# A change to a kernel

A Trainium2 kernel in Tile. Each change is traced through the code before it is run; then its result is given, and at the end why.

## The inputs

From the reference program:

~~~python
D_MODEL = 1024
BATCH = 1
SEQ = 512
DEPTH = 2
CHUNK = 64
Q_BLOCK = 128
N_MIXERS = 2
N_RET_LAYERS = (DEPTH + 1) // 2
N_DIFF_LAYERS = DEPTH // 2
MIX_WIDTH = D_MODEL
MEM_LEN = 256
MEM_HEADS = 4
MEM_HEAD_DIM = 64
MEM_WIDTH = MEM_HEADS * MEM_HEAD_DIM
MAIN_WIDTH = MIX_WIDTH - MEM_WIDTH
RET_HEADS = 6
RET_V_DIM = MAIN_WIDTH // RET_HEADS
RET_QK_DIM = RET_V_DIM // 2
DIFF_HEADS = 6
DIFF_HEAD_DIM = MAIN_WIDTH // (2 * DIFF_HEADS)
DIFF_V_DIM = 2 * DIFF_HEAD_DIM
IN_WIDTH = 3 * MAIN_WIDTH + MEM_WIDTH
FFN_DIM = -(-8 * D_MODEL // (3 * 256)) * 256
EPS = 1e-6
kernel_name = 'hybrid_retention_diffattn_block'
_drawn_inputs = setup_inputs
def setup_inputs(seed: int = 0) -> dict:
    key = jax.random.key(seed)
    ks = jax.random.split(key, 24)
    n = jax.random.normal
    f = jnp.float32
    def gain(k, shape):
        return 1.0 + 0.02 * n(k, shape, f)
    return {
        'x': n(ks[0], (BATCH, SEQ, D_MODEL), f),
        'mem': n(ks[1], (BATCH, MEM_LEN, D_MODEL), f),
        'attn_norm_w': gain(ks[2], (DEPTH, D_MODEL)),
        'w_in': n(ks[3], (DEPTH, D_MODEL, IN_WIDTH), f) * D_MODEL ** -0.5,
        'w_out': n(ks[4], (DEPTH, MIX_WIDTH, D_MODEL), f) * MIX_WIDTH ** -0.5,
        'mem_norm_w': gain(ks[5], (D_MODEL,)),
        'w_mem_kv': n(ks[6], (DEPTH, D_MODEL, 2 * MEM_WIDTH), f) * D_MODEL ** -0.5,
        'mem_q_norm_w': gain(ks[7], (DEPTH, MEM_HEAD_DIM)),
        'mem_k_norm_w': gain(ks[8], (DEPTH, MEM_HEAD_DIM)),
        'ret_gn_w': gain(ks[9], (N_RET_LAYERS, RET_HEADS, RET_V_DIM)),
        'diff_q_norm_w': gain(ks[10], (N_DIFF_LAYERS, DIFF_HEAD_DIM)),
        'diff_k_norm_w': gain(ks[11], (N_DIFF_LAYERS, DIFF_HEAD_DIM)),
        'diff_lambda_q1': 0.1 * n(ks[12], (N_DIFF_LAYERS, DIFF_HEAD_DIM), f),
        'diff_lambda_k1': 0.1 * n(ks[13], (N_DIFF_LAYERS, DIFF_HEAD_DIM), f),
        'diff_lambda_q2': 0.1 * n(ks[14], (N_DIFF_LAYERS, DIFF_HEAD_DIM), f),
        'diff_lambda_k2': 0.1 * n(ks[15], (N_DIFF_LAYERS, DIFF_HEAD_DIM), f),
        'diff_subln_w': gain(ks[16], (N_DIFF_LAYERS, DIFF_V_DIM)),
        'ffn_norm_w': gain(ks[17], (DEPTH, D_MODEL)),
        'w_gate_up': n(ks[18], (DEPTH, D_MODEL, 2 * FFN_DIM), f) * D_MODEL ** -0.5,
        'w_down': n(ks[19], (DEPTH, FFN_DIM, D_MODEL), f) * FFN_DIM ** -0.5,
    }
def setup_inputs(seed=0):
    import zlib
    import numpy as np
    out = dict(_drawn_inputs(seed))
    spreads = {}
    factors = {'mem_norm_w': 8.0,
     'mem_q_norm_w': 8.0,
     'mem_k_norm_w': 8.0,
     'ret_gn_w': 4.634,
     'diff_q_norm_w': 5.833,
     'diff_k_norm_w': 6.27,
     'diff_lambda_q2': 200.0,
     'diff_subln_w': 109.597,
     'ffn_norm_w': 2.803,
     'diff_lambda_q1': 2.959}
    for name, (base, spread) in spreads.items():
        noise = np.random.default_rng([zlib.crc32(name.encode()), seed]).standard_normal(out[name].shape)
        drawn = base * np.exp(spread * noise) if base else spread * noise
        out[name] = __import__('jax').numpy.asarray(drawn.astype(out[name].dtype))
    for name, factor in factors.items():
        out[name] = (out[name] * factor).astype(out[name].dtype)
    return out
~~~

## The kernel

This version passes the check below. Parts that the changes do not touch are left out, as marked.

~~~python
import heapq
import math
from contextlib import ExitStack
import numpy as np
import concourse.bass as bass
import concourse.tile as tile
from concourse import mybir
from concourse._compat import with_exitstack
from concourse.masks import make_identity
F32 = mybir.dt.float32
F32R = mybir.dt.float32r
AF = mybir.ActivationFunctionType
ALU = mybir.AluOpType
AX = mybir.AxisListType
P = 128
D = 1024
T = 512
M = 256
KT = D // P
TT = T // P
DEPTH = 2
H = 6
HM = 4
DH = 64
MAIN = 768
FFN = 2816
NF = FFN // P
EPS = 1e-6
LAM_INIT = 0.8 - 0.6 * math.exp(-0.3)
SUBS = ((0, 8), (8, 16), (16, 22))
CW = 1024
C_ATT, C_FFN, C_MEM = 0, 16, 32
C_MQ, C_MK, C_GN, C_DQ, C_DK, C_SUB, C_LAM = 40, 42, 44, 50, 51, 52, 53
NPAR = C_LAM + 4 * DH
def in_blocks(layer):
    r = lambda a, n: list(range(a, a + n))
    if layer == 0:
        out = [("v1", r(1280, 256) + r(2304, 256)), ("v0", r(768, 512))]
        for p in range(3):
            out += [(f"q{p}", r(p * P, P)), (f"k{p}", r(384 + p * P, P))]
        out += [(f"g{h}", r(1536 + h * P, P)) for h in range(H)]
    else:
        q0, q1, q2 = [(f"qk{p}", r(p * 256, 256) + r(768 + p * 256, 256)) for p in range(3)]
        v0, v1, qc = ("v0", r(1536, 512)), ("v1", r(2048, 256)), ("qc", r(2304, 256))
        out = [q0, v0, qc, q1, q2, v1]
    return out
KV_AT = (2, 0)
# ... lines 48 to 67 left out
SPECS = chunk_specs()
INDEX = {s[0]: i for i, s in enumerate(SPECS)}
DELAY = {("pe", "act"): 0.20, ("pe", "dve"): 0.20, ("act", "pe"): 0.23, ("act", "dve"): 0.14,
         ("act", "pool"): 0.17, ("dve", "pe"): 0.20, ("dve", "act"): 0.13, ("dve", "pool"): 0.16,
         ("pool", "pe"): 0.20, ("pool", "dve"): 0.06, ("pool", "act"): 0.08}
EARLY = 0.3
def region(ap):
    step = ap.ap[0][0]
    lo = ap.offset % step
    return ap.tensor.name, lo, lo + 1 + sum(s * (n - 1) for s, n in ap.ap[1:])
def free_size(ap):
    n = 1
    for d in ap.shape[1:]:
        n *= d
    return n
class Weave:
    def __init__(self):
        self.n, self.q = 0, []
        self.clock = {"pe": 0.0, "dve": 0.0, "act": 0.0, "pool": 0.0, "dma": 0.0}
        self.written = {}
        self.floor = self.last = self.cur = 0.0
    @property
    def t(self):
        return self.clock["pe"]
    def add(self, gen, delay=0.0):
        heapq.heappush(self.q, (self.t + delay, self.n, gen))
        self.n += 1
    def run(self, engine, us, outs, ins):
        start = max(self.clock[engine], self.floor)
        for ap in ins + outs:
# ... lines 98 to 106 left out
        self.last = end
        self.cur = max(self.cur, end + 0.2)
    def backlog(self):
        return max(self.clock["dve"], self.clock["act"]) - self.t
    def step(self):
        due, _, gen = heapq.heappop(self.q)
        self.clock["pe"] = max(self.t, due - EARLY)
        self.cur = 0.0
        try:
            delay = next(gen)
        except StopIteration:
            return
        due = max(self.t, self.cur) if delay is None else self.t + delay
        heapq.heappush(self.q, (due, self.n, gen))
        self.n += 1
    def pump(self):
        while self.q and self.q[0][0] <= self.t + EARLY:
            self.step()
    def until(self, cond):
        for _ in range(100000):
            if cond():
                return
            self.step()
        raise RuntimeError("the side streams wait for each other")
class Engine:
    def __init__(self, weave, name, engine):
        self.weave, self.name, self.engine = weave, name, engine
    def __getattr__(self, op):
        call = getattr(self.engine, op)
        def go(out, *args, **kw):
            named = [v for k, v in kw.items() if isinstance(v, bass.AP) and k != "accum_out"]
            ins = [v for v in args if isinstance(v, bass.AP)] + named
            outs = [out] + [v for k, v in kw.items() if k == "accum_out"]
            n = free_size(ins[0] if op == "tensor_reduce" else out)
            if self.name == "pe":
                us = max(0.107, n * 0.000417) * (1 if ins[0].dtype == F32R or op == "transpose" else 4)
            elif self.name == "act":
                us = 0.09 + 0.00084 * n + 0.19 * ("accum_out" in kw)
            elif self.name == "pool":
                us = 0.3 + 0.165 * n if kw.get("op") == ALU.pow else 0.17 + 0.0021 * n
            elif self.name == "dma":
                us = n * P * 4 / 360e3
            else:
                us = 0.07 + 0.00104 * n + 0.06 * any(free_size(v) == 1 and n > 1 for v in ins[1:])
            if self.name == "dma":
                self.weave.clock["dma"] = max(self.weave.clock["dma"], self.weave.t)
            self.weave.run(self.name, us, outs, ins)
            return call(out, *args, **kw)
        return go
@with_exitstack
def body(ctx: ExitStack, tc: tile.TileContext, x_d, mem_d, w_d, par_d, dec_d, ali_d, out_d):
    nc = tc.nc
    const = ctx.enter_context(tc.tile_pool(name="const", bufs=1))
    sb = ctx.enter_context(tc.tile_pool(name="sb", bufs=1))
    ps = ctx.enter_context(tc.tile_pool(name="ps", bufs=1, space=bass.MemoryType.PSUM))
    W = Weave()
    V, A, G = Engine(W, "dve", nc.vector), Engine(W, "act", nc.scalar), Engine(W, "pool", nc.gpsimd)
    TE, DMA = Engine(W, "pe", nc.tensor), Engine(W, "dma", nc.sync)
    uid = [0]
    def nm(s):
        uid[0] += 1
        return f"{s}_{uid[0]}"
    def page(tag, shape, bufs, dt=F32):
        return sb.tile(shape, dt, tag=tag, name=nm(tag), bufs=bufs)
    CAP = {"wk": 12, "qk": 16, "zo": 6, "tab": 3, "ps": 8, "acc": 4, "o": 2}
    free = dict(CAP)
    banks = [0.0] * CAP["ps"]
    def need(tag, n, also=None):
        W.until(lambda: free[tag] >= n and (also is None or free[also] >= n))
        for z in (tag, also) if also else (tag,):
            free[z] -= n
    def take(**tags):
        while any(free[tag] < n for tag, n in tags.items()):
            yield 0.5
        for tag, n in tags.items():
            free[tag] -= n
    def give(tag, n):
        free[tag] += n
        if tag == "ps":
            for _ in range(n):
                heapq.heappush(banks, W.last)
    def wk(shape, dt=F32):
        return page("wk", shape, CAP["wk"] + 1, dt)
    def qk(shape, dt=F32R):
        return page("qk", shape, CAP["qk"], dt)
    def zo(shape, dt=F32):
        return page("zo", shape, CAP["zo"], dt)
    def tab(shape):
        return page("tab", shape, 3)
    def small(n):
        return page("sm", [P, n], 34)
    def bank():
        b = ps.tile([P, 512], F32, tag="ps", name=nm("ps"), bufs=CAP["ps"])
        W.written[region(b[:, :])[0]] = [(0, 512, heapq.heappop(banks), "dve")]
        return b
    def acc():
        need("ps", 1, "acc")
        return bank()
    def f(ap):
        return ap.bitcast(F32)
    ident = const.tile([P, P], F32, name="ident")
    make_identity(nc, ident)
    ones = const.tile([P, P], F32, name="ones")
    nc.vector.memset(ones, 1.0)
    mhalf = const.tile([P, 16], F32, name="mhalf")
    nc.vector.memset(mhalf, -0.5)
    mvH = const.tile([P, 2, HM, P], F32R, name="mvH")
    mvL = const.tile([P, 2, HM, P], F32R, name="mvL")
    nc.gpsimd.memset(f(mvH), 0.0)
    nc.gpsimd.memset(f(mvL), 0.0)
    mkH = const.tile([P, 2, M], F32R, name="mkH")
    mkL = const.tile([P, 2, M], F32R, name="mkL")
    xT = [const.tile([P, T], F32, name=f"xT{k}") for k in range(KT)]
    par = const.tile([P, NPAR], F32, name="par")
    der = const.tile([P, 8], F32, name="der")
    def col(c):
        return par[:, c:c + 1]
    def mm3(out, a, b, start, stop):
        (aH, aL), (bH, bL) = a, b
        TE.matmul(out, lhsT=aH, rhs=bH, start=start, stop=False)
        TE.matmul(out, lhsT=aH, rhs=bL, start=False, stop=False)
        TE.matmul(out, lhsT=aL, rhs=bH, start=False, stop=stop)
    def transpose(out, src):
        TE.transpose(out, src, ident)
    def split_h(dH, src, scale=None):
        if scale is None:
            A.activation(dH, src, AF.Copy)
        else:
            A.activation(dH, src, AF.Copy, scale=scale)
    def split_l(dH, dL, src, scale=None):
        if scale is None:
            V.tensor_tensor(dL, src, f(dH), op=ALU.subtract)
        else:
            V.scalar_tensor_tensor(dL, src, scale, f(dH), op0=ALU.mult, op1=ALU.subtract)
    def split(dH, dL, src, scale=None):
        split_h(dH, src, scale)
        split_l(dH, dL, src, scale)
    def split_later(*parts):
        for dH, _, *src in parts:
            split_h(dH, *src)
        yield
        for p in parts:
            split_l(*p)
    def power(dst, src, n):
        G.tensor_tensor(dst, src, mhalf[:, :n], op=ALU.pow)
    loaded, staged = {}, {}
    def stage_load(i):
        if i in loaded or i >= len(SPECS):
            return
        n = SPECS[i][4] * len(SPECS[i][5])
        raw = page("wr", [P, CW], 3)
        parts = 2 if i < 4 else 1
        cuts = [slice(j * n // parts, (j + 1) * n // parts) for j in range(parts)]
        for s in cuts:
            DMA.dma_start(raw[:, s], w_d[i][:, s])
        loaded[i] = raw, cuts, n
    def stage(i):
        if i in staged or i >= len(SPECS):
            return
        stage_load(i)
        raw, cuts, n = loaded[i]
        W.floor = W.t
        wH = page("wh", [P, CW], 3, F32R)
        wL = page("wl", [P, CW], 3, F32R)
        for s in cuts:
            split_h(wH[:, s], raw[:, s])
            if SPECS[i][0][0] == "in" and SPECS[i][0][1] == 1:
                G.tensor_tensor(wL[:, s], raw[:, s], f(wH[:, s]), op=ALU.subtract)
            else:
                split_l(wH[:, s], wL[:, s], raw[:, s])
        W.floor = 0.0
        staged[i] = [t[:, :n].rearrange("p (k n) -> p k n", k=SPECS[i][4]) for t in (wH, wL)]
    def chunk(*key, ahead=2):
        i = INDEX[key]
        for j in range(ahead + 1 if i > 3 else 1):
            stage(i + j)
        top = max(staged)
        for j in range(top + 1, top + 3):
            stage_load(j)
        return staged.pop(i)
    def xw_page():
        return page("xw", [P, T], 2 * KT, F32R)
    def add_square(sq_sum, s, first):
        if first:
            A.activation(sq_sum, s, AF.Square)
        else:
            sq = tab([P, T])[:, :sq_sum.shape[1]]
            A.activation(sq, s, AF.Square)
            G.tensor_tensor(sq_sum, sq_sum, sq, op=ALU.add)
    def sum_squares(srcs, ntok):
        sq_sum = tab([P, T])[:, :ntok]
        for k, s in enumerate(srcs):
            add_square(sq_sum, s, k == 0)
        return sq_sum
    class Norm:
        pass
    def token_norm(srcs, ntok, out, bc=False, sq_sum=None, after=lambda: None):
        n = ntok // P
        if sq_sum is None:
            yield from take(tab=2)
            sq_sum = sum_squares(srcs, ntok)
        give("tab", 1)
        after()
        yield
        yield from take(ps=1)
        pr = bank()
        for t in range(n):
            TE.matmul(pr[:, t:t + 1], lhsT=sq_sum[:, t * P:(t + 1) * P], rhs=ones[:, 0:1], start=True, stop=True)
        give("tab", 1)
        m, e, r = [page("r", [P, TT], 8)[:, :n] for _ in range(3)]
        V.tensor_scalar(m, pr[:, :n], 1.0 / D, EPS, op0=ALU.mult, op1=ALU.add)
        V.tensor_scalar(e, m, EPS, None, op0=ALU.mult)
        power(r, m, n)
        give("ps", 1)
        out.m, out.em, out.r = m, e, r
        if bc:
            yield from take(wk=1)
            diag = wk([P, T])
            for t in range(TT):
                V.tensor_scalar(diag[:, t * P:(t + 1) * P], ident, r[:, t:t + 1], None, op0=ALU.mult)
            yield
            yield from take(ps=1, tab=1)
            pb = bank()
            TE.matmul(pb, lhsT=ones, rhs=diag, start=True, stop=True)
            give("wk", 1)
            out.bc = tab([P, T])
            A.activation(out.bc, pb, AF.Copy)
            give("ps", 1)
    def norm_x(c, bc=False):
        xw = []
        for k in range(KT):
            h_, l_ = xw_page(), xw_page()
            split(h_, l_, xT[k], scale=col(c + k))
            xw.append((h_, l_))
        nrm = Norm()
        W.add(token_norm(xT, T, nrm, bc))
        W.pump()
        return xw, nrm
    def first_norm(c, nrm):
        xw, sq_sum = [], tab([P, T])
        free["tab"] -= 2
        def before(i):
            for k in (2 * i, 2 * i + 1):
                h_, l_ = xw_page(), xw_page()
                split(h_, l_, xT[k], scale=col(c + k))
                xw.append((h_, l_))
            for k in (2 * i, 2 * i + 1):
                add_square(sq_sum, xT[k], k == 0)
            if i == 3:
                W.add(token_norm(None, T, nrm, sq_sum=sq_sum))
        return xw, before
    def tok_block(layer, name, xw, evac, before=lambda i: None):
        accs = []
        for i in range(4):
            before(i)
            wH, wL = chunk("in", layer, name, i)
            for t in range(TT):
                ts = slice(t * P, (t + 1) * P)
                if i == 0:
                    accs.append(acc())
                for kk in range(2):
                    k = 2 * i + kk
                    mm3(accs[t], (xw[k][0][:, ts], xw[k][1][:, ts]), (wH[:, kk, :], wL[:, kk, :]), k == 0, k == KT - 1)
                if i == 3:
                    evac(t, accs[t])
                W.pump()
    def tok_block_half(layer, name, xw, evac):
        ws = [chunk("in", layer, name, i, ahead=2 - i) for i in range(2)]
        for t in range(TT):
            a = acc()
            ts = slice(t * P, (t + 1) * P)
            for k in range(KT):
                w = ws[k // 4]
                mm3(a[:, :256], (xw[k][0][:, ts], xw[k][1][:, ts]), (w[0][:, k % 4, :], w[1][:, k % 4, :]), k == 0, k == KT - 1)
                if k == KT - 1:
                    evac(t, a[:, :256])
                if k % 4 == 3:
                    W.pump()
    def feat_tile(a, w, acts, first=True, last=True):
        for i, (k, act) in enumerate(acts):
            mm3(a, (w[0][:, k, :], w[1][:, k, :]), act, first and i == 0, last and i == len(acts) - 1)
            W.pump()
    def group_norm(src, em, groups, dst):
        n = groups * DH
        sq = wk([P, n])
        A.activation(sq, src, AF.Square)
        ms = small(groups)
        V.tensor_reduce(ms, sq.rearrange("p (g d) -> p g d", d=DH), axis=AX.X, op=ALU.add)
        mt, q = small(groups), small(groups)
        V.tensor_scalar(mt, ms, 1.0 / DH, em, op0=ALU.mult, op1=ALU.add)
        power(q, mt, groups)
        yield
        V.tensor_tensor(dst.rearrange("p (g d) -> p g d", d=DH), src.rearrange("p (g d) -> p g d", d=DH),
                                q.unsqueeze(2).to_broadcast([P, groups, DH]), op=ALU.mult)
    def head_norm(z, po, em):
        sq = wk([P, TT, P])
        A.activation(sq, po.rearrange("p (t e) -> p t e", t=TT), AF.Square)
        ms, mt, q = small(TT), small(TT), small(TT)
        V.tensor_reduce(ms, sq, axis=AX.X, op=ALU.add)
        V.scalar_tensor_tensor(mt, ms, 1.0 / P, em, op0=ALU.mult, op1=ALU.add)
        power(q, mt, TT)
        yield
        V.tensor_tensor(z, po.rearrange("p (t e) -> p t e", t=TT), q.unsqueeze(2).to_broadcast([P, TT, P]), op=ALU.mult)
    def mem_load(layer):
        if layer == 0:
            free["qk"] -= 8
            hs, ls = [[qk([P, 2, M]) for _ in range(4)] for _ in range(2)]
        else:
            hs, ls = [[page("v", [P, 3, M], 8, F32R) for _ in range(3)] for _ in range(2)]
        raws = [zo([P, 2, M]) for _ in range(4)]
        free["zo"] -= 4
        n = 2 if layer == 0 else 3
        wm = [(hs[k // n][:, k % n, :], ls[k // n][:, k % n, :]) for k in range(KT)]
        srcs = [raws[k // 2][:, k % 2, :] for k in range(KT)]
        def load(kp):
            DMA.dma_start(raws[kp], mem_d[kp])
        def prepare(kp):
            for k in (2 * kp, 2 * kp + 1):
                split(*wm[k], srcs[k], scale=col(C_MEM + k))
        return wm, srcs, load, prepare
    def mem_kv(layer, mem, before=lambda i: None):
        wm, srcs, load, prepare = mem
        need("ps", 2, "o")
        accs = [bank() for _ in range(2)]
        for i in range(4):
            before(i)
            wH, wL = chunk("kv", layer, i)
            for m in range(2):
                ms = slice(m * P, (m + 1) * P)
                for kk in range(2):
                    k = 2 * i + kk
                    mm3(accs[m], (wm[k][0][:, ms], wm[k][1][:, ms]), (wH[:, kk, :], wL[:, kk, :]), k == 0, k == KT - 1)
                    W.pump()
        if layer == 0:
            give("qk", 8)
        mem_norm = Norm()
        W.add(mem_side(layer, accs, srcs, mem_norm), 1.0)
        return mem_norm
    def mem_side(layer, accs, srcs, nrm):
        for m in range(2):
            for par_ in range(2):
                src = accs[m][:, 256:512].rearrange("p (a b d) -> p a b d", a=2, b=2)[:, :, par_, :]
                o = slice(par_ * DH, (par_ + 1) * DH)
                dH, dL = [z[:, m].rearrange("p (a b) d -> p a b d", b=2)[:, :, par_, o] for z in (mvH, mvL)]
                split(dH, dL, src)
        yield from token_norm(srcs, M, nrm, after=lambda: give("zo", 4))
        yield from take(wk=2)
        mkn = []
        for m in range(2):
            mkn.append(wk([P, 256]))
            yield from group_norm(accs[m][:, :256], nrm.em[:, m:m + 1], 4, mkn[m])
        give("ps", 2)
        give("o", 2)
        yield
        for m in range(2):
            yield from take(ps=1)
            pt = bank()
            for hp in range(2):
                transpose(pt[:, hp * P:(hp + 1) * P], mkn[m][:, hp * P:(hp + 1) * P])
            ms = slice(m * P, (m + 1) * P)
            split(mkH[:, :, ms], mkL[:, :, ms], pt[:, :256].rearrange("p (a b) -> p a b", a=2), scale=col(C_MK + layer))
            give("ps", 1)
            yield
        give("wk", 2)
        nrm.done = True
    def qc_evac(layer, t, a, nrm, qcs):
        while not hasattr(nrm, "r"):
            yield 1.0
        yield from take(wk=1)
        qn = wk([P, 256])
        yield from group_norm(a, nrm.em[:, t:t + 1], 4, qn)
        give("ps", 1)
        give("acc", 1)
        yield
        yield from take(ps=1)
        pt = bank()
        for hp in range(2):
            transpose(pt[:, hp * P:(hp + 1) * P], qn[:, hp * P:(hp + 1) * P])
        ts = slice(t * P, (t + 1) * P)
        yield from split_later((qcs[0][:, :, ts], qcs[1][:, :, ts], pt[:, :256].rearrange("p (a b) -> p a b", a=2),
                                der[:, layer:layer + 1]))
        give("wk", 1)
        give("ps", 1)
        qcs[2].append(t)
    def qc_pages():
        return page("qc", [P, 2, T], 2, F32R), page("qc", [P, 2, T], 2, F32R), []
    def mem_attention(qcs, mem_norm, opage, done, pages):
        while len(qcs[2]) < TT or not hasattr(mem_norm, "done"):
            yield 1.0
        yield
        for hp in range(2):
            yield from take(ps=1, o=1)
            po = bank()
            for par_ in range(2):
                rows = slice(par_ * DH, (par_ + 1) * DH)
                hm = 2 * hp + par_
                yield from take(wk=6)
                pts = [wk([P, 2, M]) for _ in range(2)]
                sums, rs = small(4), small(4)
                yield from take(ps=2)
                scs = [bank(), bank()]
                for t in range(TT):
                    mm3(scs[t // 2][:, t % 2 * M:(t % 2 + 1) * M], (qcs[0][rows, hp, t * P:(t + 1) * P], qcs[1][rows, hp, t * P:(t + 1) * P]),
                        (mkH[rows, hp, :], mkL[rows, hp, :]), True, True)
                for tp in range(2):
                    mn = small(2)
                    V.tensor_reduce(mn, scs[tp].rearrange("p (a m) -> p a m", a=2), axis=AX.X, op=ALU.min)
                    for u in range(2):
                        A.activation(pts[tp][:, u, :], scs[tp][:, u * M:(u + 1) * M], AF.Exp, bias=mn[:, u:u + 1],
                                     scale=-1.0, accum_out=sums[:, 2 * tp + u:2 * tp + u + 1])
                give("ps", 2)
                yield
                V.reciprocal(rs, sums)
                for t in range(TT):
                    p_ = pts[t // 2][:, t % 2, :]
                    V.tensor_scalar(p_, p_, rs[:, t:t + 1], None, op0=ALU.mult)
                yield
                parts = []
                for m in range(2):
                    yield from take(ps=1)
                    tb = bank()
                    for t in range(TT):
                        transpose(tb[:, t * P:(t + 1) * P], pts[t // 2][:, t % 2, m * P:(m + 1) * P])
                    pH, pL = wk([P, T], F32R), wk([P, T], F32R)
                    yield from split_later((pH, pL, tb, mem_norm.r[:, m:m + 1]))
                    give("ps", 1)
                    parts.append((pH, pL))
                    yield
                for m in range(2):
                    mm3(po, (mvH[:, m, hm, :], mvL[:, m, hm, :]), parts[m], par_ == 0 and m == 0, par_ == 1 and m == 1)
                give("wk", 6)
            yield from pages()
            oH, oL = opage(), opage()
            yield from split_later((oH, oL, po))
            give("ps", 1)
            give("o", 1)
            done.append((oH, oL))
    def transpose_head(z):
        tb = bank()
        for t in range(TT):
            transpose(tb[:, t * P:(t + 1) * P], z[:, t, :])
        return tb
    def retention_layer(layer, xw, nrm, mem, before):
        vt = [(page("v", [P, MAIN], 8, F32R), page("v", [P, MAIN], 8, F32R)) for _ in range(TT)]
        qcs = qc_pages()
        oT, om, sg = {}, [], {}
        r2 = page("r", [P, TT], 8)
        def evac_v1(t, a):
            split(vt[t][0][:, 512:], vt[t][1][:, 512:], a[:, :256])
            W.add(qc_evac(layer, t, a[:, 256:512], nrm, qcs))
        tok_block(layer, "v1", xw, evac_v1, before)
        for i in range(4):
            mem[2](i)
        def evac_v0(t, a):
            split(vt[t][0][:, :512], vt[t][1][:, :512], a)
            give("ps", 1)
            give("acc", 1)
        tok_block(layer, "v0", xw, evac_v0)
        mem_norm = mem_kv(layer, mem, mem[3])
        W.until(lambda: hasattr(nrm, "r"))
        V.tensor_tensor(r2, nrm.r, nrm.r, op=ALU.mult)
        diag = wk([P, T])
        for t in range(TT):
            V.tensor_scalar(diag[:, t * P:(t + 1) * P], ident, nrm.r[:, t:t + 1], None, op0=ALU.mult)
        need("ps", 1)
        pb = bank()
        TE.matmul(pb, lhsT=ones, rhs=diag, start=True, stop=True)
        give("ps", 1)
        need("tab", 1)
        rb = tab([P, T])
        A.activation(rb, pb, AF.Copy)
        pairs = set()
        def qk_proj(p):
            res = []
            for c in "qk":
                a = acc()
                feat_tile(a, chunk("in", layer, f"{c}{p}", 0), list(enumerate(xw)))
                W.until(lambda: free["qk"] >= 7)
                need("qk", 2)
                pairs.add(f"{c}{p}")
                h_, l_ = qk([P, T]), qk([P, T])
                split(h_, l_, a)
                give("ps", 1)
                give("acc", 1)
                res.append((h_, l_))
            return res
        def attend(h, qh, kh):
# ... lines 594 to 650 left out
            y = sg[h]
            V.scalar_tensor_tensor(y, tb, col(C_GN + h), y, op0=ALU.mult, op1=ALU.mult)
            give("ps", 1)
            oH, oL = qk([P, T]), qk([P, T])
            yield from split_later((oH, oL, y))
            oT[h] = (oH, oL)
            give("zo", 1)
            give("wk", 1)
        started = [0]
        def out_pages():
            while free["qk"] < (2 if started[0] == H else 7 if "k2" in pairs else 11):
                yield 0.5
            yield from take(qk=2)
        def lane(p, qh, kh):
            for h in (2 * p, 2 * p + 1):
                while started[0] < h or W.backlog() > 4.0:
                    yield 0.5
                W.add(attend(h, qh, kh))
                yield 1.0
        W.add(mem_attention(qcs, mem_norm, lambda: qk([P, T]), om, out_pages))
        for p in range(3):
            qh, kh = qk_proj(p)
            W.add(lane(p, qh, kh), 2.0)
        for h in range(H):
            a = acc()
            feat_tile(a, chunk("in", layer, f"g{h}", 0), list(enumerate(xw)))
            W.until(lambda: free["wk"] >= 6)
            need("wk", 1)
            y = wk([P, T])
            V.tensor_tensor(y, a, rb, op=ALU.mult)
            give("ps", 1)
            give("acc", 1)
            A.activation(y, y, AF.Silu)
            sg[h] = y
        return oT, om
    def diff_layer(layer, xw, nrm, mem_norm):
        lam, subw, dqn = der[:, 2:3], der[:, 3:4], der[:, 4:5]
        vt = [(page("v", [P, MAIN], 8, F32R), page("v", [P, MAIN], 8, F32R)) for _ in range(TT)]
        qcs = qc_pages()
        oT, om = {}, []
        vready = [set(), set()]
        def evac_v0(t, a):
            W.until(lambda: hasattr(nrm, "r"))
            split(vt[t][0][:, :512], vt[t][1][:, :512], a, scale=nrm.r[:, t:t + 1])
            give("ps", 1)
            give("acc", 1)
            vready[0].add(t)
        def evac_v1(t, a):
            W.until(lambda: hasattr(nrm, "r"))
            split(vt[t][0][:, 512:], vt[t][1][:, 512:], a, scale=nrm.r[:, t:t + 1])
            give("ps", 1)
            give("acc", 1)
            vready[1].add(t)
        def evac_qk(res, t, a, ready):
            while not hasattr(nrm, "r"):
                yield 0.5
            yield from take(wk=1)
# ... lines 708 to 722 left out
        def qk_proj(p):
            res, ready = [], []
            def evac(t, a):
                if t == 0:
                    need("qk", 8)
                    res.extend((qk([P, T]), qk([P, T])) for _ in range(4))
                W.add(evac_qk(res, t, a, ready))
            tok_block(layer, f"qk{p}", xw, evac)
            W.add(lane(p, res, ready))
# ... lines 732 to 828 left out
        def lane(p, res, ready):
            while len(ready) < TT or len(lanes) < p:
                yield 1.0
            yield
            for i in range(2):
                yield from take(tab=1)
                st = {"ali": tab([P, T]), "s0": page("s0", [P, TT], 6), "av": 0, "started": 0, "p": {}, "done": set(),
                      "pages": [[], []]}
                DMA.dma_start(st["ali"], ali_d[2 * p + i])
                for a in range(TT):
                    while free["wk"] < 6 + 2 * (a // 2) or st["started"] < a or W.backlog() > 4.0:
                        yield 0.5
                    if a == 0 and i == 0:
                        yield 3.0
                    if a != 1:
                        yield from take(wk=2)
                        st["pages"][a // 2] += [wk([P, T]) for _ in range(2)]
                    W.add(unit(2 * p + i, a, res[i], res[2 + i], st))
                    yield 0.5
            lanes.append(p)
        W.add(mem_attention(qcs, mem_norm, lambda: zo([P, T], F32R), om, lambda: take(zo=2)))
        for name, _ in in_blocks(layer):
            if name == "v0":
                tok_block(layer, name, xw, evac_v0)
            elif name == "v1":
                tok_block_half(layer, name, xw, evac_v1)
            elif name == "qc":
                tok_block_half(layer, name, xw, lambda t, a: W.add(qc_evac(layer, t, a, nrm, qcs)))
            else:
                qk_proj(int(name[2]))
        projected.append(True)
        return oT, om
    def add_x(d, a, last):
        V.tensor_tensor(xT[d], a, xT[d], op=ALU.add)
        give("ps", 1)
        give("acc", 1)
        if last:
            DMA.dma_start(out_d[d], xT[d])
    def out_proj(layer, oT, om, early):
        late = [h for h in range(H) if h not in early]
        def acts(heads):
            W.until(lambda: all(h in oT for h in heads))
            return [(h, oT[h]) for h in heads]
        def mems():
            W.until(lambda: len(om) == 2)
            return [(H + i, om[i]) for i in range(2)]
        ws, accs = [], []
        for d in range(3):
            ws.append(chunk("out", layer, d, ahead=2 - d))
            accs.append(acc())
            feat_tile(accs[d], ws[d], acts(early) + mems(), True, False)
        for d in range(3):
            feat_tile(accs[d], ws[d], acts(late), False, True)
            add_x(d, accs[d], False)
            stage(INDEX["out", layer, d] + 3)
        for d in range(3, KT):
            w = chunk("out", layer, d)
            a = acc()
            feat_tile(a, w, acts(early) + mems() + acts(late))
            add_x(d, a, False)
        free.update(CAP)
    def swiglu(accs, rb):
        gu = [wk([P, T]), wk([P, T])]
        for u in range(2):
            V.tensor_tensor(gu[u], accs[u], rb, op=ALU.mult)
            give("ps", 1)
            give("acc", 1)
        A.activation(gu[0], gu[0], AF.Silu)
        G.tensor_tensor(gu[1], gu[0], gu[1], op=ALU.mult)
        yH, yL = qk([P, T]), qk([P, T])
        split(yH, yL, gu[1])
        return yH, yL
    def ffn(layer):
        xw, nrm = norm_x(C_FFN + 8 * layer, True)
        for s, (f0, f1) in enumerate(SUBS):
            ys, pending = [], []
            for f_ in range(f0, f1):
                accs = [acc(), acc()]
                for u in range(2):
                    feat_tile(accs[u], chunk("gu", layer, f_, u), list(enumerate(xw)))
                pending.append(accs)
                if not hasattr(nrm, "bc") and len(pending) < 2:
                    continue
                W.until(lambda: hasattr(nrm, "bc"))
                ys += [swiglu(accs, nrm.bc) for accs in pending]
                pending = []
            for d in range(KT):
                a = acc()
                feat_tile(a, chunk("down", layer, s, d), list(enumerate(ys)))
                add_x(d, a, layer == DEPTH - 1 and s == len(SUBS) - 1)
    warm = small(1)
    A.activation(warm, ones[:, 0:1], AF.Exp)
    nc.scalar.dma_start(par, par_d)
    need("ps", 1)
    pw = bank()
    for _ in range(10):
        TE.matmul(pw[:, :P], lhsT=ones, rhs=ones, start=True, stop=True)
    give("ps", 1)
    for i in range(4):
        for k in (2 * i, 2 * i + 1):
            DMA.dma_start(xT[k], x_d[k])
        if i < 3:
            stage_load(i)
# ... lines 932 to 934 left out
    V.tensor_tensor(prod.rearrange("p (a d) -> p a d", a=2), lv[:, :, 0, :], lv[:, :, 1, :], op=ALU.mult)
    V.tensor_reduce(lsum, prod.rearrange("p (a d) -> p a d", a=2), axis=AX.X, op=ALU.add)
    A.activation(lexp, lsum, AF.Exp)
    V.tensor_scalar(der[:, 0:2], par[:, C_MQ:C_MQ + 2], -(DH ** -0.5), None, op0=ALU.mult)
    V.tensor_tensor(der[:, 2:3], lexp[:, 1:2], lexp[:, 0:1], op=ALU.subtract)
    V.tensor_scalar(der[:, 2:3], der[:, 2:3], -LAM_INIT, None, op0=ALU.add)
    V.tensor_scalar(der[:, 3:4], col(C_SUB), 1.0 - LAM_INIT, None, op0=ALU.mult)
    V.tensor_scalar(der[:, 4:5], col(C_DQ), -(DH ** -0.5), None, op0=ALU.mult)
    nrm = Norm()
    xw, before = first_norm(C_ATT, nrm)
    out_proj(0, *retention_layer(0, xw, nrm, mem_load(0), before), [0, 1, 2, 3])
    ffn(0)
    mem1 = mem_load(1)
    for i in range(4):
        mem1[2](i)
        mem1[3](i)
    mem_norm = mem_kv(1, mem1)
    xw, nrm = norm_x(C_ATT + 8)
    out_proj(1, *diff_layer(1, xw, nrm, mem_norm), [0, 1, 2, 3])
    ffn(1)
def tables():
    p = np.arange(P)[:, None]
    c = np.arange(T)[None, :]
    dec = np.zeros((H, P, T), np.float32)
    ali = np.zeros((H, P, T), np.float32)
    for h in range(H):
        g = np.log(1.0 - 2.0 ** (-5.0 - h))
        d = np.exp(g * np.abs(c - p)) * 0.125
        dec[h] = np.where((p >= 64) & (c < 64), 0.0, d).astype(np.float32)
        slope = np.float32(2.0 ** (-8.0 * (h + 1) / H))
        b = slope * np.abs(p + 384 - c).astype(np.float32)
        ali[h] = np.where((p < 64) & (c >= 448), np.float32(1.0e38), b)
    return dec, ali
def lay_out(inp):
    x = np.ascontiguousarray(inp["x"][0].T).reshape(KT, P, T)
    mem = np.ascontiguousarray(inp["mem"][0].T.reshape(4, 2, P, M).transpose(0, 2, 1, 3))
    w = np.zeros((len(SPECS), P, CW), np.float32)
    for i, (_, name, l, row, kk, cols) in enumerate(SPECS):
        a = inp[name][l][row:row + kk * P][:, cols]
# ... lines 974 to 976 left out
    for l in range(DEPTH):
        par[:, C_ATT + 8 * l:C_ATT + 8 * l + 8] = inp["attn_norm_w"][l].reshape(KT, P).T
        par[:, C_FFN + 8 * l:C_FFN + 8 * l + 8] = inp["ffn_norm_w"][l].reshape(KT, P).T
        par[:, C_MQ + l] = np.tile(inp["mem_q_norm_w"][l], 2)
        par[:, C_MK + l] = np.tile(inp["mem_k_norm_w"][l], 2)
    par[:, C_MEM:C_MEM + 8] = inp["mem_norm_w"].reshape(KT, P).T
    par[:, C_GN:C_GN + H] = inp["ret_gn_w"][0].T
    par[:, C_DQ] = np.tile(inp["diff_q_norm_w"][0], 2)
    par[:, C_DK] = np.tile(inp["diff_k_norm_w"][0], 2)
# ... lines 986 to 989 left out
def kernel(**inputs):
# ... lines 991 to 996 left out
    aps = [nc.dram_tensor(k, a.shape, F32, kind="ExternalInput").ap() for k, a in arrays.items()]
    out = nc.dram_tensor("out_t", (KT, P, T), F32, kind="ExternalOutput").ap()
# ... lines 999 to 1004 left out
~~~

## The check

Each version is built for the chip and then run in the instruction-level simulator with its race detector on. The run must end, and the outputs must be finite and agree with the reference within bounds. A version can fail by a data race, a semaphore race, a deadlock, NaN or inf, wrong values, a read of memory that it has not written, or a refusal by the build. The simulator fills memory that was never written with NaN and refuses most reads of bytes that still belong to an earlier tile. Tile gives a tile its slot at its first write; tiles of one tag take their slots in the order in which the code first writes them, while other ready work may be reordered; a deadlock over slots is found when the kernel is built. The race detector takes semaphore waits and drains, with what follows from them, as order. Queue order serves between TensorE's matmuls and transposes, except in the row-tile case below; on another engine it does not order a compute instruction's write after an earlier compute instruction's read, whatever the distance. It also counts as data races, when nothing orders them, two engines on one PSUM bank and 32-partition quadrant, reads included; two matmuls from different row tiles of one tiling mode into one bank and quadrant; and two Pool instructions in which different Q7 cores both read or both write the same 16 partitions, the cores being counted from each operand's start partition. A wait on an engine's compute instruction covers its earlier compute instructions. Most reads of SBUF or PSUM bytes last written under another tensor's name are refused, padding included.

## Change 1, to the kernel above

~~~diff
--- before.py
+++ after.py
@@ -139,7 +139,7 @@
             outs = [out] + [v for k, v in kw.items() if k == "accum_out"]
             n = free_size(ins[0] if op == "tensor_reduce" else out)
             if self.name == "pe":
-                us = max(0.107, n * 0.000417) * (1 if ins[0].dtype == F32R or op == "transpose" else 4)
+                us = max(0.107, n * 0.000417 * (1 if op == "transpose" or kw["rhs"].dtype == F32R else 4))
             elif self.name == "act":
                 us = 0.09 + 0.00084 * n + 0.19 * ("accum_out" in kw)
             elif self.name == "pool":
@@ -194,7 +194,7 @@
     def tab(shape):
         return page("tab", shape, 3)
     def small(n):
-        return page("sm", [P, n], 34)
+        return page("sm", [P, n], 32)
     def bank():
         b = ps.tile([P, 512], F32, tag="ps", name=nm("ps"), bufs=CAP["ps"])
         W.written[region(b[:, :])[0]] = [(0, 512, heapq.heappop(banks), "dve")]
@@ -249,7 +249,7 @@
             split_l(*p)
     def power(dst, src, n):
         G.tensor_tensor(dst, src, mhalf[:, :n], op=ALU.pow)
-    loaded, staged = {}, {}
+    loaded, staged, done = {}, {}, {}
     def stage_load(i):
         if i in loaded or i >= len(SPECS):
             return
@@ -265,7 +265,7 @@
             return
         stage_load(i)
         raw, cuts, n = loaded[i]
-        W.floor = W.t
+        W.floor = done.get(i - 3, 0.0)
         wH = page("wh", [P, CW], 3, F32R)
         wL = page("wl", [P, CW], 3, F32R)
         for s in cuts:
@@ -278,6 +278,7 @@
         staged[i] = [t[:, :n].rearrange("p (k n) -> p k n", k=SPECS[i][4]) for t in (wH, wL)]
     def chunk(*key, ahead=2):
         i = INDEX[key]
+        done[i - 1] = W.t
         for j in range(ahead + 1 if i > 3 else 1):
             stage(i + j)
         top = max(staged)
@@ -313,7 +314,7 @@
         for t in range(n):
             TE.matmul(pr[:, t:t + 1], lhsT=sq_sum[:, t * P:(t + 1) * P], rhs=ones[:, 0:1], start=True, stop=True)
         give("tab", 1)
-        m, e, r = [page("r", [P, TT], 8)[:, :n] for _ in range(3)]
+        m, e, r = [page("r", [P, TT], 10)[:, :n] for _ in range(3)]
         V.tensor_scalar(m, pr[:, :n], 1.0 / D, EPS, op0=ALU.mult, op1=ALU.add)
         V.tensor_scalar(e, m, EPS, None, op0=ALU.mult)
         power(r, m, n)
@@ -332,29 +333,26 @@
             out.bc = tab([P, T])
             A.activation(out.bc, pb, AF.Copy)
             give("ps", 1)
-    def norm_x(c, bc=False):
-        xw = []
-        for k in range(KT):
+    class NormX:
+        def __init__(self, c, bc=False):
+            self.c, self.bc, self.xw, self.nrm, self.open = c, bc, [], Norm(), None
+        def low(self):
+            if self.open is not None:
+                split_l(*self.open)
+                self.open = None
+        def add(self, k):
+            if k == 0:
+                need("tab", 2)
+                self.sq_sum = tab([P, T])
+            self.low()
             h_, l_ = xw_page(), xw_page()
-            split(h_, l_, xT[k], scale=col(c + k))
-            xw.append((h_, l_))
-        nrm = Norm()
-        W.add(token_norm(xT, T, nrm, bc))
-        W.pump()
-        return xw, nrm
-    def first_norm(c, nrm):
-        xw, sq_sum = [], tab([P, T])
-        free["tab"] -= 2
-        def before(i):
-            for k in (2 * i, 2 * i + 1):
-                h_, l_ = xw_page(), xw_page()
-                split(h_, l_, xT[k], scale=col(c + k))
-                xw.append((h_, l_))
-            for k in (2 * i, 2 * i + 1):
-                add_square(sq_sum, xT[k], k == 0)
-            if i == 3:
-                W.add(token_norm(None, T, nrm, sq_sum=sq_sum))
-        return xw, before
+            self.xw.append((h_, l_))
+            self.open = h_, l_, xT[k], col(self.c + k)
+            split_h(h_, xT[k], col(self.c + k))
+            add_square(self.sq_sum, xT[k], k == 0)
+            if k == KT - 1:
+                self.low()
+                W.add(token_norm(None, T, self.nrm, self.bc, self.sq_sum))
     def tok_block(layer, name, xw, evac, before=lambda i: None):
         accs = []
         for i in range(4):
@@ -424,7 +422,7 @@
             for k in (2 * kp, 2 * kp + 1):
                 split(*wm[k], srcs[k], scale=col(C_MEM + k))
         return wm, srcs, load, prepare
-    def mem_kv(layer, mem, before=lambda i: None):
+    def mem_kv(layer, mem, mem_norm, before=lambda i: None):
         wm, srcs, load, prepare = mem
         need("ps", 2, "o")
         accs = [bank() for _ in range(2)]
@@ -439,9 +437,7 @@
                     W.pump()
         if layer == 0:
             give("qk", 8)
-        mem_norm = Norm()
         W.add(mem_side(layer, accs, srcs, mem_norm), 1.0)
-        return mem_norm
     def mem_side(layer, accs, srcs, nrm):
         for m in range(2):
             for par_ in range(2):
@@ -449,7 +445,10 @@
                 o = slice(par_ * DH, (par_ + 1) * DH)
                 dH, dL = [z[:, m].rearrange("p (a b) d -> p a b d", b=2)[:, :, par_, o] for z in (mvH, mvL)]
                 split(dH, dL, src)
-        yield from token_norm(srcs, M, nrm, after=lambda: give("zo", 4))
+        if layer == 0:
+            yield from token_norm(srcs, M, nrm, after=lambda: give("zo", 4))
+        else:
+            give("zo", 4)
         yield from take(wk=2)
         mkn = []
         for m in range(2):
@@ -468,7 +467,7 @@
             give("ps", 1)
             yield
         give("wk", 2)
-        nrm.done = True
+        nrm.done = layer
     def qc_evac(layer, t, a, nrm, qcs):
         while not hasattr(nrm, "r"):
             yield 1.0
@@ -490,8 +489,8 @@
         qcs[2].append(t)
     def qc_pages():
         return page("qc", [P, 2, T], 2, F32R), page("qc", [P, 2, T], 2, F32R), []
-    def mem_attention(qcs, mem_norm, opage, done, pages):
-        while len(qcs[2]) < TT or not hasattr(mem_norm, "done"):
+    def mem_attention(layer, qcs, mem_norm, opage, done, pages):
+        while len(qcs[2]) < TT or getattr(mem_norm, "done", -1) != layer:
             yield 1.0
         yield
         for hp in range(2):
@@ -546,15 +545,20 @@
         for t in range(TT):
             transpose(tb[:, t * P:(t + 1) * P], z[:, t, :])
         return tb
-    def retention_layer(layer, xw, nrm, mem, before):
+    def retention_layer(layer, first, mem, mem_norm):
+        xw, nrm = first.xw, first.nrm
         vt = [(page("v", [P, MAIN], 8, F32R), page("v", [P, MAIN], 8, F32R)) for _ in range(TT)]
         qcs = qc_pages()
         oT, om, sg = {}, [], {}
-        r2 = page("r", [P, TT], 8)
+        r2 = page("r", [P, TT], 10)
         def evac_v1(t, a):
             split(vt[t][0][:, 512:], vt[t][1][:, 512:], a[:, :256])
             W.add(qc_evac(layer, t, a[:, 256:512], nrm, qcs))
-        tok_block(layer, "v1", xw, evac_v1, before)
+        def arrived(i):
+            for k in (2 * i, 2 * i + 1):
+                first.add(k)
+            first.low()
+        tok_block(layer, "v1", xw, evac_v1, arrived)
         for i in range(4):
             mem[2](i)
         def evac_v0(t, a):
@@ -562,7 +566,7 @@
             give("ps", 1)
             give("acc", 1)
         tok_block(layer, "v0", xw, evac_v0)
-        mem_norm = mem_kv(layer, mem, mem[3])
+        mem_kv(layer, mem, mem_norm, mem[3])
         W.until(lambda: hasattr(nrm, "r"))
         V.tensor_tensor(r2, nrm.r, nrm.r, op=ALU.mult)
         diag = wk([P, T])
@@ -667,7 +671,7 @@
                     yield 0.5
                 W.add(attend(h, qh, kh))
                 yield 1.0
-        W.add(mem_attention(qcs, mem_norm, lambda: qk([P, T]), om, out_pages))
+        W.add(mem_attention(layer, qcs, mem_norm, lambda: qk([P, T]), om, out_pages))
         for p in range(3):
             qh, kh = qk_proj(p)
             W.add(lane(p, qh, kh), 2.0)
@@ -682,6 +686,7 @@
             give("acc", 1)
             A.activation(y, y, AF.Silu)
             sg[h] = y
+        give("tab", 1)
         return oT, om
     def diff_layer(layer, xw, nrm, mem_norm):
         lam, subw, dqn = der[:, 2:3], der[:, 3:4], der[:, 4:5]
@@ -846,7 +851,7 @@
                     W.add(unit(2 * p + i, a, res[i], res[2 + i], st))
                     yield 0.5
             lanes.append(p)
-        W.add(mem_attention(qcs, mem_norm, lambda: zo([P, T], F32R), om, lambda: take(zo=2)))
+        W.add(mem_attention(layer, qcs, mem_norm, lambda: zo([P, T], F32R), om, lambda: take(zo=2)))
         for name, _ in in_blocks(layer):
             if name == "v0":
                 tok_block(layer, name, xw, evac_v0)
@@ -858,13 +863,11 @@
                 qk_proj(int(name[2]))
         projected.append(True)
         return oT, om
-    def add_x(d, a, last):
+    def add_x(d, a):
         V.tensor_tensor(xT[d], a, xT[d], op=ALU.add)
         give("ps", 1)
         give("acc", 1)
-        if last:
-            DMA.dma_start(out_d[d], xT[d])
-    def out_proj(layer, oT, om, early):
+    def out_proj(layer, oT, om, early, norm):
         late = [h for h in range(H) if h not in early]
         def acts(heads):
             W.until(lambda: all(h in oT for h in heads))
@@ -879,14 +882,21 @@
             feat_tile(accs[d], ws[d], acts(early) + mems(), True, False)
         for d in range(3):
             feat_tile(accs[d], ws[d], acts(late), False, True)
-            add_x(d, accs[d], False)
+            add_x(d, accs[d])
+            norm.add(d)
+            done[INDEX["out", layer, d]] = W.t
             stage(INDEX["out", layer, d] + 3)
         for d in range(3, KT):
             w = chunk("out", layer, d)
             a = acc()
             feat_tile(a, w, acts(early) + mems() + acts(late))
-            add_x(d, a, False)
-        free.update(CAP)
+            add_x(d, a)
+            if d < 6:
+                norm.add(d)
+        for tag in ("qk", "zo"):
+            free[tag] = CAP[tag]
+        for d in range(6, KT):
+            norm.add(d)
     def swiglu(accs, rb):
         gu = [wk([P, T]), wk([P, T])]
         for u in range(2):
@@ -898,8 +908,8 @@
         yH, yL = qk([P, T]), qk([P, T])
         split(yH, yL, gu[1])
         return yH, yL
-    def ffn(layer):
-        xw, nrm = norm_x(C_FFN + 8 * layer, True)
+    def ffn(layer, norm, finished):
+        xw, nrm = norm.xw, norm.nrm
         for s, (f0, f1) in enumerate(SUBS):
             ys, pending = [], []
             for f_ in range(f0, f1):
@@ -912,10 +922,14 @@
                 W.until(lambda: hasattr(nrm, "bc"))
                 ys += [swiglu(accs, nrm.bc) for accs in pending]
                 pending = []
+            if s == len(SUBS) - 1:
+                give("tab", 1)
             for d in range(KT):
                 a = acc()
                 feat_tile(a, chunk("down", layer, s, d), list(enumerate(ys)))
-                add_x(d, a, layer == DEPTH - 1 and s == len(SUBS) - 1)
+                add_x(d, a)
+                if s == len(SUBS) - 1:
+                    finished(d)
     warm = small(1)
     A.activation(warm, ones[:, 0:1], AF.Exp)
     nc.scalar.dma_start(par, par_d)
@@ -940,18 +954,24 @@
     V.tensor_scalar(der[:, 2:3], der[:, 2:3], -LAM_INIT, None, op0=ALU.add)
     V.tensor_scalar(der[:, 3:4], col(C_SUB), 1.0 - LAM_INIT, None, op0=ALU.mult)
     V.tensor_scalar(der[:, 4:5], col(C_DQ), -(DH ** -0.5), None, op0=ALU.mult)
-    nrm = Norm()
-    xw, before = first_norm(C_ATT, nrm)
-    out_proj(0, *retention_layer(0, xw, nrm, mem_load(0), before), [0, 1, 2, 3])
-    ffn(0)
-    mem1 = mem_load(1)
-    for i in range(4):
-        mem1[2](i)
-        mem1[3](i)
-    mem_norm = mem_kv(1, mem1)
-    xw, nrm = norm_x(C_ATT + 8)
-    out_proj(1, *diff_layer(1, xw, nrm, mem_norm), [0, 1, 2, 3])
-    ffn(1)
+    mem_norm = Norm()
+    norms = [NormX(c, bc) for c, bc in ((C_ATT, False), (C_FFN, True), (C_ATT + 8, False), (C_FFN + 8, True))]
+    outs = retention_layer(0, norms[0], mem_load(0), mem_norm)
+    out_proj(0, *outs, [0, 1, 2, 3], norms[1])
+    mem = []
+    def between(d):
+        norms[2].add(d)
+        if d == 0:
+            mem.extend(mem_load(1))
+            for i in range(4):
+                mem[2](i)
+        elif d < 5:
+            mem[3](d - 1)
+    ffn(0, norms[1], between)
+    mem_kv(1, mem, mem_norm)
+    outs = diff_layer(1, norms[2].xw, norms[2].nrm, mem_norm)
+    out_proj(1, *outs, [0, 1, 2, 3], norms[3])
+    ffn(1, norms[3], lambda d: DMA.dma_start(out_d[d], xT[d]))
 def tables():
     p = np.arange(P)[:, None]
     c = np.arange(T)[None, :]
~~~

### Trace

1. Hunks in order.
- `us` for "pe": the host's cost estimate now reads `kw["rhs"].dtype`.
- `small`: tag "sm" goes from 34 to 32 slots.
- `done` dict, `W.floor`, `done[i - 1] = W.t`: estimator clock only.
- Tag "r": 8 to 10 slots, in `token_norm` and for `r2`.
- `NormX` replaces `norm_x` and `first_norm`: tags "xw" (16) and "tab" (3).
- `mem_kv`, `mem_side`, `mem_attention`: one `mem_norm` for both layers; `done` holds a layer number.
- `retention_layer`: `arrived`, and `give("tab", 1)` at the end.
- `add_x`, `out_proj`, `ffn`: norms are fed tile by tile; `free.update(CAP)` shrinks to "qk" and "zo"; `finished(d)` is called.
- Main sequence: `between` loads and prepares mem for layer 1 inside `ffn(0)`.

2. Cost line. Every printed matmul passes `rhs=`: `mm3`, the `ones` products and the warm-up. For `transpose`, `op == "transpose"` is true first, so `kw["rhs"]` is never evaluated. Matmuls inside `attend` and `unit` are left out. The value only orders the side generators, so it can change interleaving but no operand.

3. Space. "r" pages are `[P, TT]`, 16 bytes; printed "sm" pages are at most 4 floats. Both pad to the same 32-byte page, so +2 and -2 cancel. No other `bufs` changes.

4. Does "sm" fit in 32? Printed holders across a yield are `q` in each `group_norm` and `head_norm` (`ms`, `mt` die at once), and `sums` in `mem_attention`, with `mn` and `rs` short. Four `qc_evac` streams give about 4 live, attention 2, a handful of `attend` streams a few each. That is well below 32. `unit` and `evac_qk` are left out, so their share cannot be counted; this is a residual risk of D, not a finding.

5. "r" slots. Layer 0 holds `nrm` m, e, r (3), `r2` (1) and mem m, e, r (3). `mem_norm.em` and `.r` now live into layer 1, where `mem_side` reads `nrm.em[:, m:m + 1]` and `mem_attention` reads `mem_norm.r`. With the FFN norm's three added after layer 0's norm is finished, the peak is about 7 of 10. `m` has no printed long-lived reader. No starvation follows.

6. Is the layer-0 mem statistic right for layer 1? It is the mean square of `mem_d` columns, independent of layer; `C_MEM` is also common. `mem[2](i)` reloads the same `mem_d`. The values match those the old second `token_norm` computed.

7. Gate on `done`. Layer 0: unset gives -1, not 0, so it waits; then `nrm.done = 0`. `out_proj` waits `len(om) == 2`, so layer-0 attention has been issued before `mem_side(1)` rewrites `mvH` and `mkH`. Layer 1: 0 != 1, so attention waits for the new `mkH`. The names do not clash: `mem_attention`'s list `done` is a parameter shadowing the dict, and the dict is used only in `stage`, `chunk` and `out_proj`.

8. `NormX.add` by hand. k=0: `need("tab", 2)`, `sq_sum` allocated, `low()` does nothing, `split_h(h_, xT[0], col)` passes scale positionally, and Square writes `sq_sum`. k=1: `low()` first writes l_0 from `(h_, l_, xT[0], col)`, matching `split_l(dH, dL, src, scale)`. k=7: `low()` writes l_6, h_7 is written, Square accumulates, `low()` writes l_7, then `token_norm(None, T, nrm, bc, sq_sum)` matches its signature. All sixteen pages are written before any matmul of a complete norm.
In the first layer `arrived(i)` adds 2i and 2i+1 and then calls `low()`, so `tok_block` at i reads only k=2i, 2i+1, both halves written.

9. Does `xw` reuse collide? `norms[1].add(0)` comes in `out_proj(0)`, after all of `retention_layer`'s projections, the g heads being last, have been issued. `norms[2].add(0)` comes in the last "down" loop, after every "gu" `feat_tile` of s=2. `norms[3].add(0)` follows `diff_layer`'s blocks. So each old page's last reader precedes the new first write in code order, and 16 slots suffice.

10. Is `xT[d]` final when read? In `out_proj` each d is added once and `norm.add(d)` follows `add_x`; d=6 and 7 wait for the loop's end. In `ffn`, `finished(d)` runs only for `s == len(SUBS) - 1`. For layer 1 the lambda stores `xT[d]` after the same addition. The order of k is 0..7 each time.

11. "tab" count now that the reset is gone. First norm: 3-2, then two `give` calls, 3. Mem norm: -2, +2. `rb`: -1, and the new `give("tab", 1)` after the last g head's multiply, 3. `norms[1]`: -2, +2, bc -1, then +1 before the last "down" loop, so `norms[2].add(0)` finds 3. Its two return in `token_norm`. In `diff_layer` six `take(tab=1)` calls draw on 3, so `unit` must return most of them; whether the last heads do is in left-out lines. `norms[3].add(0)` needs 2 free. Physically, `sq_sum` plus one temporary plus at most one other fits the 3 slots, and each temporary dies at its Pool add.

12. "wk", "ps", "acc", "o" without reset. `banks` was never reset, yet `bank()` pops it, so "ps" was already balanced. `mem_attention` takes and gives six "wk" per half; `qc_evac` and `mem_side` return theirs; `sg` takes one and `attend` prints `give("wk", 1)`. `add_x`, the evacuations and `swiglu` return "acc". "o" is 2 and 2 for mem, 1 and 1 per attention pass. A leak inside `attend`, `unit` or `evac_qk` cannot be checked; no printed line shows one.

13. `between`. d=0 calls `mem_load(1)`: "zo" was reset to 6, minus 4; then four loads. d=1..4 call `mem[3](0..3)`, so all eight splits precede `mem_kv(1)`. The six "v" pages follow the last layer-0 read of `vt`; `diff_layer`'s eight are first written after `mem_kv` has issued its reads. `mem_side` gives "zo" back at once; the only readers of `srcs` are the already issued `prepare` splits. "qk" pages for `ys` are untouched by layer 1's mem.

14. Engines. The added Pool operations read and write SBUF only, on all 128 partitions, so each Q7 core keeps its own sixteen. The Trainium skill's GPSIMD page describes that ownership of 16 partitions per core. `xT` is read by ScalarE and VectorE after a VectorE write, with Tile placing the waits. The PSUM accumulator in `add_x` is read by VectorE alone, as before.

15. Weighing. The riskiest new access is `norms[2].add(d)` writing "xw" and "tab" pages inside `ffn(0)`; it is closed by all gate-up tiles preceding it and by `give("tab", 1)` before the loop. The carried-over counters and "sm" at 32 rest partly on unseen lines; if something fails, slots or the host counters would be first. The printed lines show no fault, so the forecast is that the version passes.

Verdict before the run: it passes the check (chance of passing: 83 in 100).

### Result

The version passed the check.

## Why change 1 passed

A near version read memory that it had not written, or went out of bounds:

~~~text
RuntimeError: Attempt to read data for sbuf tensor xw_36_163 (id: 57) accessed memory that's uninitialized
~~~

From that version to this one:

~~~diff
--- before.py
+++ after.py
@@ -555,5 +555,9 @@
             split(vt[t][0][:, 512:], vt[t][1][:, 512:], a[:, :256])
             W.add(qc_evac(layer, t, a[:, 256:512], nrm, qcs))
-        tok_block(layer, "v1", xw, evac_v1, lambda i: [first.add(k) for k in (2 * i, 2 * i + 1)])
+        def arrived(i):
+            for k in (2 * i, 2 * i + 1):
+                first.add(k)
+            first.low()
+        tok_block(layer, "v1", xw, evac_v1, arrived)
         for i in range(4):
             mem[2](i)
~~~

The easiest place to break is the first norm. `NormX.add(k)` issues `split_h` for page k but leaves its low half open. Without `first.low()`, the matching `split_l` runs only at the next `add`, or inside `add` when `k == KT - 1`.

The other three norms add all eight tiles before any projection reads them. The first norm is consumed while it grows: `tok_block` calls `before(i)`, then `mm3` reads both halves of `xw[2 * i]` and `xw[2 * i + 1]`. After `first.add(0)` and `first.add(1)`, l_0 is written and l_1 is not. The same gap would follow for l_3 and l_5; k = 7 closes itself.

`first.low()` at the end of `arrived` closes each odd page before the matmuls. The near version differs only there, and its message names `xw_36_163` as uninitialized: likely l_1, since the message gives neither the index nor the reader.

The rule comes from the check and the message: most reads of bytes never written are refused, this one included. Tile orders a read after writes already in the code; a write issued later cannot feed it. In the passing kernel before the change, `first_norm` called the full `split` for each k, which wrote both halves at once.

On a chip. No chip run of this version is shown, and a pass in the simulator leaves that open.

The trace in hindsight. The forecast was right. Step 8 decided it: it ran k = 0, 1 and 7, then noted that `arrived(i)` "then calls `low()`", so both halves of 2i and 2i+1 are written. It did not say that without that call the odd low page stays open, and step 15 ranked `norms[2].add(d)` as riskiest instead.



Step 12's "so "ps" was already balanced" is only an inference: eight entries in `banks` could hide a small leak. Steps 4, 11 and 12 rested on left-out lines of `attend`, `unit` and `evac_qk`. The result settles for this build that 32 "sm" slots suffice and that the "tab", "wk", "ps", "acc" and "o" counters carry over without the reset. It does not show how much slack is left.

To carry over. When a change defers one half of a two-part write to the next call, check each consumer that reads between calls, at the last item of each group, and find the flush that comes before that read.
